# A change to a kernel

A Trainium2 kernel in raw Bass. Each change is traced through the code before it is run; then its result is given, and at the end why.

## The inputs

From the reference program:

~~~python
D_MODEL = 1024
BATCH = 1
SEQ = 256
DEPTH = 2
CHUNK = 64
Q_BLOCK = 128
NORM_EPS = 1e-6
NEG_INF = -1e30
N_EVEN = (DEPTH + 1) // 2
N_ODD = DEPTH // 2
RWKV_HEAD_DIM = 64
RWKV_WIDTH = D_MODEL // 2
RWKV_HEADS = RWKV_WIDTH // RWKV_HEAD_DIM
DECAY_LORA = 64
ICLR_LORA = 64
GATE_LORA = 160
RWKV_GN_EPS = 1e-5 * RWKV_HEAD_DIM
RWKV_SPLITS = (RWKV_WIDTH, 2 * RWKV_WIDTH, 3 * RWKV_WIDTH,
               3 * RWKV_WIDTH + DECAY_LORA, 3 * RWKV_WIDTH + DECAY_LORA + ICLR_LORA)
RWKV_COLS = 3 * RWKV_WIDTH + DECAY_LORA + ICLR_LORA + GATE_LORA
S5_WIDTH = D_MODEL - RWKV_WIDTH
S5_GROUP = 16
S5_GROUPS = S5_WIDTH // S5_GROUP
S5_STATE = 64
S5_DT_MIN = 1e-3
S5_DT_MAX = 1e-1
IN_COLS = RWKV_COLS + S5_WIDTH
MIX_WIDTH = RWKV_WIDTH + S5_WIDTH
DIFF_HEAD_DIM = 64
DIFF_V_DIM = 2 * DIFF_HEAD_DIM
DIFF_HEADS = D_MODEL // DIFF_V_DIM
DIFF_WIDTH = DIFF_HEADS * DIFF_V_DIM
MEM_LEN = 256
MEM_HEADS = 4
MEM_HEAD_DIM = D_MODEL // MEM_HEADS
D_FF = 2816
N_EXPERTS = 8
TOP_K = 2
def setup_inputs(seed=0):
    out = dict(first_inputs(seed))
    for name, value in second_inputs(seed + 1).items():
        if name != "x":
            out[name + "_2"] = value
    return out
def setup_inputs(seed=0):
    import zlib
    import numpy as np
    out = dict(_drawn_inputs(seed))
    spreads = {}
    factors = {'norm_xattn': 4.277,
     'norm_mem': 3.4,
     'xa_q_gain': 3.645,
     'xa_k_gain': 3.684,
     'rw_k_k': 7.463,
     's5_lam_re': 200.0,
     's5_b_glu': 2.719,
     'da_lam_q1': 25.817,
     'q_norm_2': 3.664,
     'conv_b_2': 5.832,
     'da_q_gain': 4.366,
     'da_k_gain': 4.727,
     'da_lam_k2': 4.632,
     'da_sub_gain': 4.121,
     'moe_b_router': 16.68}
    for name, (base, spread) in spreads.items():
        noise = np.random.default_rng([zlib.crc32(name.encode()), seed]).standard_normal(out[name].shape)
        drawn = base * np.exp(spread * noise) if base else spread * noise
        out[name] = jnp.asarray(drawn.astype(out[name].dtype))
    for name, factor in factors.items():
        out[name] = (out[name] * factor).astype(out[name].dtype)
    return out
~~~

## The kernel

This version passes the check below. Parts that the changes do not touch are left out, as marked.

~~~python
from contextlib import ExitStack
import numpy as np
import concourse.bass as bass
from concourse import mybir
F32 = mybir.dt.float32
F32R = mybir.dt.float32r
ALU = mybir.AluOpType
ACT = mybir.ActivationFunctionType
AX_X = mybir.AxisListType.X
P = 128
T = 256
TT = T // P
D = 1024
DT = D // P
# ... lines 15 to 20 left out
N_EXPERTS = 8
# ... lines 22 to 25 left out
SPLITS = 3
# ... lines 27 to 47 left out
    c["slots"] = np.tile(np.arange(T, dtype=f), (P, 1))
# ... lines 49 to 52 left out
    rows = [strict, upto, folded, -upto]
    half = np.arange(64)
# ... lines 55 to 58 left out
    rows.append(np.tile(np.eye(64, dtype=f), (2, 1)))
    c["chunk_masks"] = np.concatenate(rows, 1)
    half = 16
# ... lines 62 to 80 left out
        self.sem, self.base, self.total = sem, 0, 0
    def tick(self, n=1):
        self.total += n
        return n
    def at(self, n):
        return self.base + n
class Chunk:
    def __init__(self, slot, use, src, dst, pos):
        self.slot, self.use, self.src, self.dst, self.pos = slot, use, src, dst, pos
        self.release = None
def build(nc, ins, out, stop):
    with ExitStack() as ctx:
# ... lines 93 to 95 left out
        def sig(name):
            if name not in signals:
                signals[name] = Signal(ctx.enter_context(nc.semaphore(name)))
            return signals[name]
# ... lines 100 to 105 left out
        ident = sb("ident", P)
        ones = sb("ones", P)
        half_ones = sb("half_ones", P)
        SCRATCH = 33600
        scratch = sb("scratch", SCRATCH)
# ... lines 111 to 113 left out
        bank = [both[:, 0], both[:, 1]]
# ... lines 115 to 119 left out
        def take(*shape):
            n = int(np.prod(shape))
            v = scratch[:, used[0]:used[0] + n]
            used[0] += n
            assert used[0] <= SCRATCH, used[0]
            names = " ".join(f"a{k}" for k in range(len(shape)))
            if len(shape) == 1:
                return v
            return v.rearrange(f"p ({names}) -> p {names}", **{f"a{k}": shape[k] for k in range(len(shape))})
# ... lines 129 to 138 left out
        tiles_done = sig("tiles_done")
        landed = [sig(f"landed{i}") for i in range(RING)]
        phases = [0]
        block = ctx.enter_context(nc.Block())
# ... lines 143 to 147 left out
                def _(eng):
                    eng.drain().then_inc(fence.sem, 1)
                    eng.wait_ge(fence.sem, n)
# ... lines 151 to 177 left out
        def need(pe, c):
            pe.wait_ge(landed[c.slot].sem, 16 * (c.use + 1))
# ... lines 180 to 182 left out
            return pe.matmul(dst, l[1], r[0], start=False, stop=last_, skip_group_check=True)
        def ordered(eng, s, ins_):
# ... lines 185 to 190 stand in the diff
        def vec(name, src, n, w=P, rep=1):
            COLS[name] = at[0]
            for q in range(rep):
                loads.append((at[0], n, q * w, w, src))
# ... lines 195 to 220 left out
        at[0] = 2 * P
# ... lines 222 to 226 left out
        for a, n, off, w, src in loads:
# ... lines 228 to 238 left out
        NORM_AT = OP_AT - 5 * T - 8
# ... lines 240 to 245 left out
        x_col = scratch[:, NORM_AT + 2 * T:NORM_AT + 2 * T + 8]
        x_sum = scratch[:, NORM_AT + 2 * T + 8:NORM_AT + 3 * T + 8]
        x_sq = scratch[:, NORM_AT + 3 * T + 8:NORM_AT + 5 * T + 8].rearrange("p (a b) -> p a b", a=2)
        def rebase():
            for s in signals.values():
                s.base = s.total
        class Weights:
# ... lines 253 to 287 left out
            def need(self, pe, n):
                pe.wait_ge(self.rest.sem, n + 1)
        weights = Weights()
        evicted = sig("tiles_evicted")
        tile_no = [0]
        flow = {}
        x_hi, x_lo, x_squared, x_gathered = sig("x_hi"), sig("x_lo"), sig("x_squared"), sig("x_gathered")
        x_summed, x_rooted, h_new = sig("x_summed"), sig("x_rooted"), sig("h_new")
        def next_bank(pe):
            n = tile_no[0]
            tile_no[0] += 1
            if n >= 4:
                pe.wait_ge(evicted.sem, n - 3)
            return bank[n % 4]
        def tile3(pe, c, a, x, ready=None):
# ... lines 303 to 313 left out
        def wide_rows(pe, c, half, banks, x, between=None):
# ... lines 315 to 318 left out
            for t in range(TT):
# ... lines 320 to 324 left out
                if half or t:
                    mm.then_inc(tiles_done.sem, tiles_done.tick())
                    marks.append(tiles_done.total)
                if t == 0 and between is not None:
                    between(pe)
            weights.done[c] = tiles_done.total
            return marks
# ... lines 332 to 342 stand in the diff
                    pool.tensor_tensor(x_sum, x_sum, x_sq[:, n % 2], ALU.add).then_inc(x_gathered.sem, x_gathered.tick())
        def carry_hi(act, n, gain, plain, parts=x_parts):
            act.activation(x_plain[:, n] if plain else parts[:, 0, n], h[:, n], ACT.Copy, scale=gain(n))\
               .then_inc(x_hi.sem, x_hi.tick())
        def carry_square(act, n):
            if n >= 3:
                act.wait_ge(x_gathered.sem, x_gathered.at(n - 2))
            act.activation(x_sq[:, n % 2] if n else x_sum, h[:, n], ACT.Square).then_inc(x_squared.sem, x_squared.tick())
        def carry_lo(dve, n, gain, plain, parts=x_parts):
            if not plain:
                dve.wait_ge(x_hi.sem, x_hi.at(n + 1))
                dve.scalar_tensor_tensor(out=parts[:, 1, n], in0=h[:, n], scalar=gain(n),
                                         in1=parts[:, 0, n].bitcast(F32), op0=ALU.mult, op1=ALU.subtract)\
                   .then_inc(x_lo.sem, x_lo.tick())
        def sum_x(pe, full=True, rows=False):
            pe.wait_ge(x_gathered.sem, flow["gathered"])
            if full:
                mm = pe.matmul(bank[7][:, 0:T], ones[:], x_sum, start=True, stop=True)
            for t in range(TT if rows else 0):
                mm = pe.matmul(bank[7][:, T + 2 * t:T + 2 * t + 2], x_sum[:, t * P:(t + 1) * P], ones[:, 0:2], start=True,
                               stop=True)
            mm.then_inc(x_summed.sem, x_summed.tick())
        def root_x(act, full=True, rows=False, load=False):
            if load:
                act.preload_act_table_set(LN_EXP)
            act.wait_ge(x_summed.sem, x_summed.at(1))
# ... lines 369 to 380 left out
        def out_share(pe, c0, n, b, ks, ready):
            w, a = weights.view(c0 + n // 2), n % 2 * P
            for k in ks:
                pe.wait_ge(*ready(k))
                mm = three(pe, b[:, 0:T], [v[:, k, a:a + P] for v in w], [o_parts[:, i, k] for i in range(2)], k == 0, k == DT - 1)
            if ks[-1] == DT - 1:
# ... lines 387 to 393 stand in the diff
                first = begun[0]
            @block.tensor
            def _(pe):
                if begun:
                    banks = [begun[1]] + [next_bank(pe) for _ in range(3)]
                    weights.need(pe, c0 + 1)
                    out_share(pe, c0, 0, banks[0], (EARLY,), ready)
# ... lines 401 to 409 left out
            def _(dve):
                for n in range(DT):
                    dve.wait_ge(tiles_done.sem, marks[n])
                    dve.tensor_tensor(h[:, n], bank[(first + n) % 4][:, 0:T], h[:, n], ALU.add)\
                       .then_inc(evicted.sem, evicted.tick())
# ... lines 415 to 421 left out
            def _(act):
                for n in range(DT):
                    act.wait_ge(evicted.sem, first + n + 1)
                    carry_hi(act, n, gain, plain)
                    carry_square(act, n)
                    if n == 0 and early is not None:
# ... lines 428 to 434 stand in the diff
                for b in range(4):
                    dve.wait_ge(tiles_done.sem, made[b])
                    dve.tensor_tensor(h[:, 2 * b:2 * b + 2], banks[b][:, :].rearrange("p (a b) -> p a b", a=2),
                                      h[:, 2 * b:2 * b + 2], ALU.add).then_inc(h_new.sem, h_new.tick())
                    if b < 3 and used_up[b] is not None:
                        weights.lower(dve, used_up[b])
                    for q in range(2):
                        carry_lo(dve, 2 * b + q, gain, False)
                weights.lower(dve, used_up[3])
            @block.scalar
            def _(act):
                for b in range(4):
                    if b < 3 and used_up[b] is not None:
                        weights.upper(act, used_up[b])
                    act.wait_ge(h_new.sem, h_new.at(b + 1))
                    for q in range(2):
                        carry_hi(act, 2 * b + q, gain, False)
                    for q in range(2):
                        carry_square(act, 2 * b + q)
                weights.upper(act, used_up[3])
            gather_squares()
        def setup():
# ... lines 457 to 460 left out
            tables = take(5, P)
# ... lines 462 to 464 left out
            consts_in, rows_in, memory_in = sig("consts_in"), sig("rows_in"), sig("memory_in")
            vectors_in, late_in = sig("vectors_in"), sig("late_vectors_in")
            early, late = [c for c in pieces if c[0] < 2 * P], [c for c in pieces if c[0] >= 2 * P]
            turned, moved, cleared = sig("turned"), sig("moved"), sig("cleared")
            @block.gpsimd
            def _(pool):
                pool.memset(tables, 0.0).then_inc(cleared.sem, cleared.tick())
                pool.memset(ones[:], 1.0).then_inc(cleared.sem, cleared.tick())
                for c, v in ((EPS_COL, EPS), (ZERO_COL, 0.0), (GN_COL, 1e-5 * 64), (RS_COL, 9 * LN2), (ONE_COL, 1.0)):
                    pool.memset(misc[:, c:c + 1], v).then_inc(cleared.sem, cleared.tick())
            @block.sync
            def _(sp):
                sp.wait_ge(cleared.sem, cleared.at(1))
                for a, n, off, w, src in early:
                    sp.dma_start(tables[a % P:a % P + n, a // P, off:off + w], src)\
                      .then_inc(vectors_in.sem, vectors_in.tick(16))
# ... lines 481 to 535 left out
            def _(dve):
                for i, dst in enumerate((h, memn)):
                    for m in range(DT):
                        n = i * DT + m
                        dve.wait_ge(turned.sem, turned.at(n + 1))
                        dve.tensor_copy(dst[:, m], bank[n % 4][:, 0:T]).then_inc(dve_own.sem, dve_own.tick())
                for n in range(5):
                    dve.wait_ge(turned.sem, turned.at(2 * DT + n + 1))
                    dve.tensor_copy(col[:, n * P:(n + 1) * P], bank[(4 + n) % 8][:, 0:P])
# ... lines 545 to 548 left out
        EARLY = 5
        def attend(items, last, on=None, meanwhile=None):
# ... lines 551 to 556 left out
            if on is not None:
                o_sq, o_log, o_root = x_sq, x_log, x_root
            scored, soft_in, raised, weighed = sig("scored"), sig("soft_in"), sig("raised"), sig("weighed")
            turned, moved, mixed, stored = sig("turned"), sig("moved"), sig("mixed"), sig("out_copied")
            o_squared, o_summed, o_rooted, o_normed = (sig(n) for n in ("squared", "summed", "rooted", "normed"))
            o_hi, o_lo = sig("parts_hi"), sig("parts_lo")
            N = len(items)
            tail = 0 if on is None else 6
            tiles_before = tile_no[0]
            def head(i, lag):
                hd, odd = divmod(i - lag, 2)
                return hd if on is not None and not odd and 0 <= hd < N // 2 else None
# ... lines 569 to 571 left out
            def _(pe):
                for i in range(N + 3 + tail):
# ... lines 574 to 587 left out
                    if 2 <= i < N + 2:
# ... lines 589 to 595 left out
                        mm.then_inc(turned.sem, turned.tick())
                    if 3 <= i < N + 3:
# ... lines 598 to 600 left out
                        if j >= 2:
                            pe.wait_ge(stored.sem, stored.at(j - 1))
                        base, rows, vals, _ = items[j]["out"]
                        for m, val in enumerate(vals):
                            for kt in range(kts):
                                mm = pe.matmul(bank[6 + j % 2][base:base + rows, m * P:(m + 1) * P], val(kt),
                                               pt[:, j % 3, kt], start=kt == 0, stop=kt == kts - 1)
# ... lines 608 to 618 stand in the diff
                    if i < N:
                        nk = items[i]["nk"]
# ... lines 621 to 645 left out
                    if 4 <= i < N + 4:
                        j = i - 4
                        base, rows, vals, dst = items[j]["out"]
# ... lines 649 to 668 left out
            def _(act):
                for i in range(N + 2 + tail):
                    if i < N:
                        nk = items[i]["nk"]
                        for c in range(C):
                            act.wait_ge(soft_in.sem, soft_in.at(C * i + c + 1))
                            if i >= 4:
                                act.wait_ge(turned.sem, turned.at(i - 3))
# ... lines 677 to 679 left out
                    if 2 <= i < N + 2:
                        j = i - 2
                        nk = items[j]["nk"]
                        act.wait_ge(turned.sem, turned.at(j + 1))
                        if j >= 3:
                            act.wait_ge(mixed.sem, mixed.at(j - 2))
# ... lines 686 to 699 stand in the diff
                        ordered(act, act_own, act.activation(o_log, bank[3][:, 0:T], ACT.Ln, scale=1.0 / P,
                                                             bias=misc[:, EPS_COL:EPS_COL + 1]))
# ... lines 702 to 704 left out
            return (stored.sem, stored.base) if on is None else (o_lo.sem, o_lo.base)
        def cross_attention(l, plan_, memory=None):
            rebase()
# ... lines 708 to 714 left out
            if memory:
                buckets, table, future, vec_ = take(384), take(6), take(384), take(384)
                consts_in, boarded = sig("consts_in"), sig("bias_boarded")
# ... lines 718 to 723 left out
            heads = [[2 * i, 2 * i + 1] for i in range(4)]
            G = 4 if memory else 8
            N = 2 * G + (0 if memory else 4)
            first, marks = tile_no[0], []
            squared, summed, rooted, normed = sig("squared"), sig("summed"), sig("rooted"), sig("normed")
            m_hi, m_lo, cleared = sig("parts_hi"), sig("parts_lo"), sig("cleared")
# ... lines 730 to 734 left out
            def gain(n):
                return colv("xa_q_gain" if n < 8 else "xa_k_gain", 1, 2 * l + n % 2)
            @block.gpsimd
            def _(pool):
                pool.memset(no_bias, 0.0).then_inc(cleared.sem, cleared.tick())
# ... lines 740 to 856 left out
        def up_and_down(xp, acts, c0, free, ready, after=None, wide=False, begin=None, emptied=None,
                        by_token=None):
# ... lines 859 to 993 left out
            def _(pool):
                for i in range(0, FT, 2):
                    for j in (i, i + 1):
                        pool.wait_ge(gated.sem, gated.at(j + 1))
                        if j >= 2:
                            pool.wait_ge(multiplied.sem, multiplied.at(j - 1))
                        pool.tensor_tensor(sgr[:, j % 2], sg[:, j % 2], x_root, ALU.mult)\
                            .then_inc(widened.sem, widened.tick())
                    for j in (i, i + 1):
                        rest_of_act(pool, j, prod, acts)
# ... lines 1004 to 1025 left out
        def load_const(dst, name, where=None):
            s_ = sig("consts_in")
            @block.scalar
            def _(act):
                act.dma_start(dst, ins[name]).then_inc(s_.sem, s_.tick(16))
        def diff_mixer(plan_):
# ... lines 1032 to 1038 left out
            lam_ready, summed_lam, consts_in = sig("lam_ready"), sig("summed_lam"), sig("consts_in")
            squared, summed, rooted, normed = sig("squared"), sig("summed"), sig("rooted"), sig("normed")
            cleared = sig("cleared")
            load_const(distance, "c_distance")
            ready, first, marks = x_ready(), tile_no[0], []
            N, LAM_AT = 2 * DT + 4, 4
            @block.gpsimd
            def _(pool):
                pool.memset(kz, 0.0).then_inc(cleared.sem, cleared.tick())
                pool.wait_ge(consts_in.sem, consts_in.at(16))
                for hd in range(DT):
                    pool.tensor_scalar(bias[:, hd], distance, -8.0 * 2.0 ** (-8.0 * (hd + 1) / DT), None, ALU.mult)\
                        .then_inc(cleared.sem, cleared.tick())
# ... lines 1052 to 1106 left out
            def _(dve):
# ... lines 1108 to 1128 left out
                for n in range(N):
# ... lines 1130 to 1142 left out
                    i_.then_inc(evicted.sem, evicted.tick())
# ... lines 1144 to 1152 left out
                dve.wait_ge(cleared.sem, cleared.at(1 + DT))
            items = []
            for hd in range(DT):
                for qt in range(TT):
                    qs, nk = slice(qt * P, (qt + 1) * P), (qt + 1) * P
                    items.append({
                        "nk": nk, "scale": 0.125, "ready": (normed.sem, normed.at(DT)),
                        "comps": [([(q[:, hd, qs], kz[:, hd, c, 0:nk])], bias[:, hd, T - nk:T]) for c in range(2)],
# ... lines 1161 to 1172 stand in the diff
        def together3(pe, specs, x, ready, between=None):
            banks = [next_bank(pe) for _ in specs]
            for c in sorted({c for c, _ in specs}):
                weights.need(pe, c)
            marks = []
            for k in range(DT):
                if k == DT - 1 and between is not None:
# ... lines 1180 to 1189 left out
        def enter(gain, first_chunk):
            arrived, carried = sig("moe_h_back"), x_lo.total - DT
            rebase()
            @block.scalar
            def _(act):
                for n in range(DT):
                    act.wait_ge(arrived.sem, n // 2 + 1)
                    carry_hi(act, n, gain, False)
                    carry_square(act, n)
                weights.upper(act, first_chunk + 2)
            @block.vector
            def _(dve):
                weights.lower(dve, first_chunk + 2)
# ... lines 1203 to 1232 left out
        def down_sums(made, y, upper=None, lower=None, load=True):
# ... lines 1234 to 1250 left out
            def _(dve):
                for b in range(3):
                    if b:
                        dve.wait_ge(x_squared.sem, x_squared.at(b + 1))
                        if b > 1:
                            dve.wait_ge(x_gathered.sem, x_gathered.at(b - 1))
                        dve.tensor_tensor(pairs[0], pairs[0], pairs[b], ALU.add)\
                           .then_inc(x_gathered.sem, x_gathered.tick())
# ... lines 1259 to 1261 left out
            def _(pe):
                pe.wait_ge(x_gathered.sem, x_gathered.at(2))
                for q in range(2):
                    pe.matmul(sums, ones[:], y[:, q], start=q == 0, stop=False)
                pe.wait_ge(x_squared.sem, x_squared.at(4))
# ... lines 1267 to 1272 stand in the diff
            def _(dve):
                dve.wait_ge(x_rooted.sem, root)
                for n in range(DT + 2):
                    if n < DT:
                        dve.scalar_tensor_tensor(out=y[:, n], in0=src(n) if src else y[:, n], scalar=post(n), in1=x_root, op0=ALU.mult,
                                                 op1=ALU.mult).then_inc(scaled.sem, scaled.tick())
                    m = 0 if n == 0 else n - 1
                    if n != 1 and m < DT:
                        dve.wait_ge(scaled.sem, scaled.at(m + 1))
# ... lines 1282 to 1294 left out
            def _(dve):
                weights.lower(dve, left)
            @block.scalar
            def _(act):
                for n in range(DT):
                    act.wait_ge(added.sem, added.at(n + 1))
                    carry_hi(act, n, gain, False)
                    carry_square(act, n)
                weights.upper(act, left)
# ... lines 1304 to 1310 left out
            def _(dve):
                weights.lower(dve, left + 1)
                weights.lower(dve, left + 2)
            @block.scalar
            def _(act):
                for n in range(DT):
                    act.wait_ge(added.sem, added.at(n + 1))
                    carry_hi(act, n, gain, False, x_first)
                    carry_square(act, n)
                weights.upper(act, left + 1)
                weights.upper(act, left + 2)
# ... lines 1322 to 1340 left out
        def hybrid(l, plan_, wide):
# ... lines 1342 to 1354 left out
            o_rows = take(TT, D)
# ... lines 1356 to 1365 left out
            consts_in, cleared = sig("consts_in"), sig("cleared")
# ... lines 1367 to 1369 left out
            def _(act):
                act.dma_start(row_f, ins["b_f_2"][l:l + 1].to_broadcast([P, 6])).then_inc(consts_in.sem, consts_in.tick(16))
# ... lines 1372 to 1381 left out
            c_, f_, a_ = plan_["c"], plan_["f"], plan_["a"]
# ... lines 1383 to 1393 left out
            base = evicted.total
# ... lines 1395 to 1397 left out
            def _(pool):
                pool.wait_ge(evicted.sem, base + place["kr", 0] + 1)
                pool.memset(spread, 0.0).then_inc(cleared.sem, cleared.tick())
# ... lines 1401 to 1585 left out
            for m in range(DT):
                for qt in range(TT):
                    qs, nk = slice(qt * P, (qt + 1) * P), (qt + 1) * P
                    heads = []
# ... lines 1590 to 1599 left out
            stored = attend_rows(pairs, used_up[order[-1]] + SPLITS, o_rows, (normed.sem, normed.at(4)), first_out)
            release(0)
            return lambda k_: (stored[0], stored[1] + k_ + 1)
        def attend_rows(pairs, last, o_rows, ready, begin):
# ... lines 1604 to 1607 left out
            turned, moved, mixed, stored, inverted = sig("turned"), sig("moved"), sig("mixed"), sig("out_copied"), sig("inverted")
            o_turned, o_hi, o_lo = sig("o_turned"), sig("parts_hi"), sig("parts_lo")
            N, t0 = len(pairs), tile_no[0]
            def o_bank(m):
                return bank[(t0 + (3 if m < DT - 1 else 1)) % 4]
# ... lines 1613 to 1615 left out
            def weighed(n):
                return bank[6 + n % 2][:, 0:130].rearrange("p (q c) -> p q c", q=2)
# ... lines 1618 to 1623 stand in the diff
                for n in range(N + 7):
                    if n < 3:
                        pe.wait_ge(evicted.sem, t0 - 2 if n < 2 else t0)
                    if n < N:
                        if n >= 3:
                            pe.wait_ge(soft_in.sem, soft_in.at(2 * n - 4))
# ... lines 1630 to 1635 stand in the diff
                        pe.wait_ge(raised.sem, raised.at(2 * j + 2))
                        if j >= 2:
                            pe.wait_ge(moved.sem, moved.at(j - 1))
                        for q in range(2):
                            for kt in range(kts):
                                i = q * kts + kt
                                mm = pe.transpose(bank[4 + j % 2][:, i * P:(i + 1) * P], p[:, j % 3, q, kt * P:(kt + 1) * P],
                                                  ident[:])
                        mm.then_inc(turned.sem, turned.tick())
                    if 3 <= n < N + 3:
# ... lines 1646 to 1648 left out
                        if j >= 2:
                            pe.wait_ge(stored.sem, stored.at(j - 1))
                        for q, (_, _, _, val) in enumerate(pairs[j][2]):
                            for kt in range(kts):
                                mm = pe.matmul(weighed(j)[:, q], pt[:, j % 2, q * kts + kt], val[:, kt], start=kt == 0,
                                               stop=kt == kts - 1)
                        mm.then_inc(mixed.sem, mixed.tick())
# ... lines 1656 to 1670 stand in the diff
                    dve.wait_ge(o_hi.sem, o_hi.at(m + 1))
                    dve.tensor_tensor(o_parts[:, 1, m], o_bank(m)[:, 0:T], o_parts[:, 0, m].bitcast(F32), ALU.subtract)\
                       .then_inc(o_lo.sem, o_lo.tick())
# ... lines 1674 to 1726 left out
        def conv_ffn(l, plan_, gain, x_first):
# ... lines 1728 to 1738 left out
            scaled, normed = sig("y_scaled"), sig("normed")
# ... lines 1740 to 1745 left out
            def free(pe, n):
# ... lines 1747 to 1761 left out
                                       "ready": lambda k: (x_lo.sem, x_lo.at(k + 1))},
# ... lines 1763 to 1853 left out
            def _(pool):
                for i in range(FT):
                    rest_of_act(pool, i, prod, acts)
# ... lines 1857 to 1889 left out
            def _(pool):
                for t in range(TT):
                    pool.wait_ge(squared.sem, squared.at(2 * t + 1))
                    pool.tensor_scalar(eps[:, t:t + 1], sums[:, 2 * t:2 * t + 1], EPS, None, ALU.add)\
                        .then_inc(based.sem, based.tick())
# ... lines 1895 to 1917 left out
            def _(act):
                store(act, 2)
                act.wait_ge(stored.sem, stored.at(64))
# ... lines 1921 to 2118 left out
            def _(pool):
                pool.memset(wide, 0.0).then_inc(zeroed.sem, zeroed.tick())
                pool.memset(ct[:, 0:2], 0.0).then_inc(zeroed.sem, zeroed.tick())
                for t in range(DT):
                    pool.wait_ge(k_rooted.sem, k_rooted.at(t // 4 + 1))
                    pool.tensor_tensor(k0[:, t], k0[:, t], krs[:, t // 2], ALU.mult).then_inc(k_normed.sem, k_normed.tick())
# ... lines 2125 to 2205 left out
                def o(i_):
                    ordered(dve, dve_own, i_)
# ... lines 2208 to 2317 left out
        def rwkv(y, v0, mixed, late, plan_):
            kept, room, zone, (r, k, v, lo), lw, om, w = mixed
            memg, v_last = late
            H, CH = 8, T // P
# ... lines 2322 to 2336 left out
            def _(pool):
                pool.memset(resets, 1.0).then_inc(reset_in.sem, reset_in.tick())
                pool.wait_ge(reset_in.sem, reset_in.at(1))
                pool.memset(resets.rearrange("p j (c t) -> p j c t", c=CH)[:, :, :, 0:1], 0.0)\
                    .then_inc(reset_in.sem, reset_in.tick())
# ... lines 2342 to 2465 left out
                def o(i_):
                    ordered(dve, dve_own, i_)
# ... lines 2468 to 2740 left out
            def _(dve):
                def o(i_):
                    ordered(dve, dve_own, i_)
# ... lines 2744 to 2774 left out
                for n in range(LV * NG + 1):
# ... lines 2776 to 2781 left out
                    if n >= 1:
                        k_ = n - 1
# ... lines 2784 to 2900 left out
        def moe(c0, o_ready, gain, gain_next):
            release(0)
            E = N_EXPERTS
            mark, xt_at = used[0], used[0]
            xt_parts = [take_parts("xt_hi", TT, D),
# ... lines 2906 to 2912 stand in the diff
            count, crowd = take(E), take(E)
# ... lines 2914 to 2945 stand in the diff
                pe.matmul(bank[7][:, E:TT * E], ones[:], pick[:, 0], start=False, stop=True, skip_group_check=True)\
                  .then_inc(placed.sem, placed.tick())
                for t in range(TT):
                    mm = pe.matmul(bank[6][:, 0:E], ones[:], pick[:, t], start=t == 0, stop=t == TT - 1)
                mm.then_inc(placed.sem, placed.tick())
            @block.scalar
# ... lines 2952 to 2962 stand in the diff
                def o(i_):
                    ordered(dve, dve_own, i_)
                def wide(v_):
# ... lines 2966 to 2989 stand in the diff
                o(dve.tensor_tensor(gates, one, wide(top[:, 5]), ALU.mult))
                o(dve.tensor_tensor(two, two, wide(top[:, 6]), ALU.mult))
                o(dve.tensor_tensor(gates, gates, two, ALU.add))
                rows_root = x_col[:, 0:4].rearrange("p (t two) -> p t two", two=2)[:, :, 0:1]
                o(dve.tensor_tensor(scaled_gates, gates, rows_root.to_broadcast([P, TT, E]), ALU.mult))
                for q in range(2):
                    dve.tensor_copy(choice[:, :, q, 1:2], rows_root)
                dve.wait_ge(placed.sem, placed.at(1))
                dve.tensor_copy(place, bank[7][:, 0:TT * E].rearrange("p (t e) -> p t e", t=TT))\
                   .then_inc(counted.sem, counted.tick())
# ... lines 3000 to 3045 left out
            gathered, fetched, tokens_lo, gate_in, gate_out, done = (
# ... lines 3047 to 3384 left out
            def dve_fast(dve):
# ... lines 3386 to 3438 left out
                for half in range(2):
                    wait(dve, y_out, E - 1, half + 1)
                    c_ = slice(half * 512, (half + 1) * 512)
                    dve.tensor_tensor(ye_parts[:, 1, c_], bank[4 + half][:, :], ye_parts[:, 0, c_].bitcast(F32), ALU.subtract)\
                       .then_inc(y_last.sem, 1)
                for b in range(4):
                    add_back(E, b, bank[(6, 7, 4, 5)[b]][:, :], b - 3, h_back)
# ... lines 3446 to 3448 left out
                for n in (DT - 2, DT - 1):
# ... lines 3450 to 3455 stand in the diff
                gather(pe, 1, FREE)
                pair_wait(pe, fetched, 0, 1)
                shares(pe, FIRST_HI[0])
                pe.wait_ge(crowd_known.sem, crowd_known.at(1))
# ... lines 3460 to 3467 left out
            def _(act):
                act.wait_ge(turned.sem, turned.at(4))
# ... lines 3470 to 3472 left out
                act.wait_ge(crowd_known.sem, crowd_known.at(1))
# ... lines 3474 to 3483 left out
            def _(dve):
                dve.wait_ge(counted.sem, counted.at(1))
                make_slots(dve, 0)
                dve.wait_ge(counted.sem, counted.at(2))
# ... lines 3488 to 3497 stand in the diff
                with dve.If(many == 0):
                    dve_fast(dve)
                with dve.Else():
                    dve.wait_ge(weights_hi.sem, weights_hi.base + 2)
                    pair_wait(dve, gathered, 0, 9)
                    with dve.Fori(0, E) as e:
# ... lines 3504 to 3525 left out
        ready = cross_attention(0, {"q": p_["q0"]}, (k0, v0))
        out_and_carry(p_["o0"], ready, lambda n: colv("norm_ffn", 1, n))
        swiglu(p_, lambda n: colv("norm_mix", 1, DT + n))
        begun, ready = diff_mixer(p_)
        out_and_carry(p_["da_o"], ready, lambda n: colv("norm_xattn", 1, DT + n), begun=begun)
        ready = cross_attention(1, {"q": p_["q1"], "k": p_["kv1"], "v": p_["kv1"] + 4})
        plans = moe(p_["o1"], ready, lambda n: colv("norm_ffn", 1, DT + n), lambda n: colv("ln_mix_pre_2", 1, n))
        enter(lambda n: colv("ln_mix_pre_2", 1, n), plans[0]["c"])
        for l, p_ in enumerate(plans):
# ... lines 3535 to 3542 left out
            gain = lambda n, l=l: colv("ln_ffn_pre_2", 1, l * DT + n)
# ... lines 3544 to 3582 left out
~~~

## The check

Each version is built for the chip and then run in the instruction-level simulator with its race detector on. The run must end, and the outputs must be finite and agree with the reference within bounds. A version can fail by a data race, a semaphore race, a deadlock, NaN or inf, wrong values, a read of memory that it has not written, or a refusal by the build. The simulator fills memory that was never written with NaN and refuses most reads of bytes that still belong to an earlier tile.

## Change 1, to the kernel above

~~~diff
--- before.py
+++ after.py
@@ -185,6 +185,9 @@
             ins_.then_inc(s.sem, s.tick())
             eng.wait_ge(s.sem, s.total)
         act_own, dve_own = sig("act_own"), sig("dve_own")
+        def stay_on(pe, b, count):
+            for _ in range(count):
+                pe.matmul(bank[b][:, 0:P], ones[:], ones[:], start=True, stop=True)
         COLS = {}
         loads = []
         at = [0]
@@ -332,11 +335,11 @@
         def x_ready():
             base = flow["x_lo"]
             return lambda k: (x_lo.sem, base + k + 1)
-        def gather_squares():
-            flow["x_hi"], flow["x_lo"], flow["gathered"] = x_hi.base, x_lo.base, x_gathered.base + DT - 1
+        def gather_squares(count=DT):
+            flow["x_hi"], flow["x_lo"], flow["gathered"] = x_hi.base, x_lo.base, x_gathered.base + count - 1
             @block.gpsimd
             def _(pool):
-                for n in range(1, DT):
+                for n in range(1, count):
                     pool.wait_ge(x_squared.sem, x_squared.at(n + 1))
                     if n > 1:
                         pool.wait_ge(x_gathered.sem, x_gathered.at(n - 1))
@@ -387,7 +390,7 @@
                 mm.then_inc(tiles_done.sem, tiles_done.tick())
                 weights.done[c0 + n // 2] = tiles_done.total
                 return tiles_done.total
-        def out_and_carry(c0, ready, gain, plain=False, early=None, begun=None):
+        def out_and_carry(c0, ready, gain, plain=False, early=None, begun=None, last_square=True):
             rebase()
             marks, first = [], tile_no[0]
             if begun:
@@ -428,7 +431,7 @@
                         early(act)
                     if n % 2:
                         weights.upper(act, c0 + n // 2 + SPLITS)
-            gather_squares()
+            gather_squares(DT if last_square else DT - 1)
         def pairs_and_carry(made, banks, gain, used_up):
             @block.vector
             def _(dve):
@@ -608,11 +611,11 @@
                         mm.then_inc(mixed.sem, mixed.tick())
                     hd = head(i, 7)
                     if hd is not None:
-                        if hd == N // 2 - 1:
-                            meanwhile(pe, (o_lo.sem, o_lo.base))
                         pe.wait_ge(o_squared.sem, o_squared.at(hd + 1))
                         pe.matmul(bank[3][:, 0:T], ones[:], o_sq[:, hd % 2], start=True, stop=True)\
                           .then_inc(o_summed.sem, o_summed.tick())
+                        if hd >= N // 2 - 2:
+                            meanwhile(pe, (o_lo.sem, o_lo.base), range(EARLY - 1) if hd < N // 2 - 1 else (EARLY - 1,))
             @block.vector
             def _(dve):
                 for i in range(N + 4 + tail):
@@ -686,14 +689,14 @@
                         act.activation(pt[:, j % 3, 0:nk // P],
                                        bank[4 + j % 2][:, 0:nk].rearrange("p (a b) -> p a b", b=P),
                                        ACT.Copy).then_inc(moved.sem, moved.tick())
+                    hd = head(i, 6)
+                    if hd is not None:
+                        act.wait_ge(stored.sem, stored.at(2 * hd + 2))
+                        act.activation(o_sq[:, hd % 2], on[:, hd % 4], ACT.Square).then_inc(o_squared.sem, o_squared.tick())
                     hd = head(i, 8)
                     if hd is not None:
                         act.wait_ge(o_normed.sem, o_normed.at(hd + 1))
                         act.activation(o_parts[:, 0, hd], on[:, hd % 4], ACT.Copy).then_inc(o_hi.sem, o_hi.tick())
-                    hd = head(i, 6)
-                    if hd is not None:
-                        act.wait_ge(stored.sem, stored.at(2 * hd + 2))
-                        act.activation(o_sq[:, hd % 2], on[:, hd % 4], ACT.Square).then_inc(o_squared.sem, o_squared.tick())
                     hd = head(i, 7)
                     if hd is not None:
                         act.wait_ge(o_summed.sem, o_summed.at(hd + 1))
@@ -1161,12 +1164,13 @@
                         "out": (0, P, [lambda kt_, m=hd: v[:, kt_, m * P:(m + 1) * P]], on[:, hd % 4:hd % 4 + 1, qs])})
             release(XP_AT)
             begun = []
-            def first_heads(pe, o_done):
+            def first_heads(pe, o_done, heads):
                 c0 = plan_["da_o"]
-                begun.append(tile_no[0])
-                begun.append(next_bank(pe))
-                weights.need(pe, c0)
-                out_share(pe, c0, 0, begun[1], range(EARLY), lambda k_: (o_done[0], o_done[1] + k_ + 1))
+                if not begun:
+                    begun.append(tile_no[0])
+                    begun.append(next_bank(pe))
+                    weights.need(pe, c0)
+                out_share(pe, c0, 0, begun[1], heads, lambda k_: (o_done[0], o_done[1] + k_ + 1))
             stored = attend(items, chunk_of(N - 1) + SPLITS, on, first_heads)
             release(0)
             return begun, lambda k_: (stored[0], stored[1] + k_ + 1)
@@ -1267,6 +1271,7 @@
                 for q in range(2):
                     mm = pe.matmul(sums, ones[:], y[:, 6 + q], start=False, stop=q == 1)
                 mm.then_inc(x_summed.sem, x_summed.tick())
+                stay_on(pe, (tile_no[0] + 1) % 4, 13)
         def add_y(y, root, post, after, src=None):
             added, scaled = sig("h_added"), sig("y_scaled")
             @block.vector
@@ -1618,6 +1623,13 @@
             def whole(n, lag):
                 m = n - lag
                 return m // 2 if m % 2 == 0 and 0 <= m // 2 < DT else None
+            def turn_o(pe, m):
+                pe.wait_ge(stored.sem, stored.at(2 * m + 2))
+                if 0 < m < DT - 1:
+                    pe.wait_ge(o_lo.sem, o_lo.at(m))
+                for t in range(TT):
+                    mm = pe.transpose(o_bank(m)[:, t * P:(t + 1) * P], o_rows[:, t, m * P:(m + 1) * P], ident[:])
+                mm.then_inc(o_turned.sem, o_turned.tick())
             @block.tensor
             def _(pe):
                 pe.wait_ge(*ready)
@@ -1630,6 +1642,9 @@
                         for q, ((l, r), _, _, _) in enumerate(pairs[n][2]):
                             mm = pe.matmul(scores(n, q), l, r, start=True, stop=True)
                         mm.then_inc(scored.sem, scored.tick())
+                    m = whole(n, 6)
+                    if m is not None and m < DT - 2:
+                        turn_o(pe, m)
                     if 2 <= n < N + 2:
                         j = n - 2
                         kts = pairs[j][1] + 1
@@ -1656,15 +1671,10 @@
                         if j == N - 2:
                             begin(pe, range(1), (o_lo.sem, o_lo.base))
                     m = whole(n, 5)
-                    if m is not None:
+                    if m is not None and m >= DT - 2:
                         if m == DT - 1:
                             begin(pe, range(1, 3), (o_lo.sem, o_lo.base))
-                        pe.wait_ge(stored.sem, stored.at(2 * m + 2))
-                        if 0 < m < DT - 1:
-                            pe.wait_ge(o_lo.sem, o_lo.at(m))
-                        for t in range(TT):
-                            mm = pe.transpose(o_bank(m)[:, t * P:(t + 1) * P], o_rows[:, t, m * P:(m + 1) * P], ident[:])
-                        mm.then_inc(o_turned.sem, o_turned.tick())
+                        turn_o(pe, m)
                 begin(pe, range(3, DT - 1), (o_lo.sem, o_lo.base))
             def rest_of_o(dve, m):
                 if m is not None:
@@ -2906,7 +2916,7 @@
                         nc.alloc_sbuf_tensor_at("xt_lo", [P, TT, D], F32R, offset=memn_at)]
             minus = take_parts("minus", P)
             slots, before = take(T), take(P)
-            wr, lg, row_b = take(DT, E), take(TT, E), take(E)
+            lg, row_b = take(TT, E), take(E)
             eq, one, two, two_l = (take(TT, E) for _ in range(4))
             pick, gates, place, scaled_gates = (take(TT, E) for _ in range(4))
             choice, share = take(TT, 2, 2), take(2, 2)
@@ -2914,32 +2924,59 @@
             top = take(8, TT)
             routing = used[0]
             x, row_l = x_plain, take(E)
+            wr, by_expert, pick_expert, restart = take(DT, 32), take(T), take(E), take(TT, E)
             assert used[0] <= NORM_AT
-            consts_in = sig("consts_in")
+            consts_in, cleared, gathered_rows = sig("consts_in"), sig("cleared"), sig("rows_in")
             def tables(act):
-                for dst, name in ((wr, "router_view"), (row_b[0:1], "moe_b_router"), (before, "c_before"), (slots, "c_slots")):
+                act.wait_ge(cleared.sem, cleared.at(1))
+                for dst, name in ((wr[:, :, 0:E], "router_view"), (row_b[0:1], "moe_b_router"), (before, "c_before"), (slots, "c_slots")):
                     act.dma_start(dst, ins[name]).then_inc(consts_in.sem, consts_in.tick(16))
-            out_and_carry(c0, o_ready, gain, True, tables)
+            def router(pe, ks):
+                for k in ks:
+                    mm = pe.matmul(bank[4][32 * (k % 4):32 * (k % 4) + 32, 0:T], wr[:, k], x[:, k], start=k < 4, stop=k >= 4,
+                                   tile_position=(0, 32 * (k % 4)))
+                return mm
+            rebase()
+            @block.gpsimd
+            def _(pool):
+                pool.memset(wr, 0.0).then_inc(cleared.sem, cleared.tick())
+            out_and_carry(c0, o_ready, gain, True, tables, last_square=False)
+            all_squares, free = x_squared.total, tile_no[0]
+            turned, copied, routed, chosen, placed = (sig(n) for n in ("turned", "copied", "routed", "chosen", "placed"))
+            rested, crowd_known, counted = sig("scaled"), sig("moe_crowd"), sig("moe_counted")
             arrived = flow["x_hi"]
             rebase()
-            turned, copied, routed, chosen, placed = (sig(n) for n in ("turned", "copied", "routed", "chosen", "placed"))
-            rested, crowd_known, counted = sig("scaled"), sig("moe_crowd"), sig("moe_counted")
             @block.tensor
             def _(pe):
+                def turns(n):
+                    half, t = divmod(n, 2)
+                    for m in range(4):
+                        mm = pe.transpose(bank[(free + n) % 4][:, m * P:(m + 1) * P], x[:, 4 * half + m, t * P:(t + 1) * P],
+                                          ident[:])
+                    mm.then_inc(turned.sem, turned.tick())
                 pe.wait_ge(consts_in.sem, consts_in.total)
-                pe.matmul(bank[6][:, 0:E], ones[0:1, :], row_b[0:1, :], start=True, stop=True)
-                for k in range(DT):
-                    pe.wait_ge(x_hi.sem, arrived + k + 1)
-                    for t in range(TT):
-                        mm = pe.matmul(bank[4 + t][:, 0:E], x[:, k, t * P:(t + 1) * P], wr[:, k], start=k == 0,
-                                       stop=k == DT - 1)
+                pe.matmul(bank[5][:, TT * E:(TT + 1) * E], ones[0:1, :], row_b[0:1, :], start=True, stop=True)
+                pe.wait_ge(x_hi.sem, arrived + 4)
+                router(pe, range(4))
+                for n in range(2):
+                    turns(n)
+                pe.wait_ge(x_hi.sem, arrived + DT)
+                router(pe, range(4, DT)).then_inc(routed.sem, routed.tick())
+                pe.wait_ge(x_gathered.sem, flow["gathered"])
+                pe.wait_ge(x_squared.sem, all_squares)
+                for t in range(TT):
+                    for q, src in enumerate((x_sum, x_sq[:, (DT - 1) % 2])):
+                        mm = pe.matmul(bank[7][:, T + 2 * t:T + 2 * t + 2], src[:, t * P:(t + 1) * P], ones[:, 0:2],
+                                       start=q == 0, stop=q == 1)
+                mm.then_inc(x_summed.sem, x_summed.tick())
+                pe.wait_ge(gathered_rows.sem, gathered_rows.at(1))
+                for t in range(TT):
+                    mm = pe.matmul(bank[5][:, t * E:(t + 1) * E], by_expert[:, t * P:(t + 1) * P], pick_expert, start=True,
+                                   stop=True)
                 mm.then_inc(routed.sem, routed.tick())
-                sum_x(pe, full=False, rows=True)
-                for n in range(4):
-                    t, half = divmod(n, 2)
-                    for m in range(4):
-                        mm = pe.transpose(bank[n][:, m * P:(m + 1) * P], x[:, 4 * half + m, t * P:(t + 1) * P], ident[:])
-                    mm.then_inc(turned.sem, turned.tick())
+                for n in range(2, 4):
+                    turns(n)
+                stay_on(pe, 6, 8)
                 pe.wait_ge(chosen.sem, chosen.at(1))
                 picks = pick.rearrange("p t e -> p (t e)")
                 pe.matmul(bank[7][:, 0:TT * E], before, picks, start=True, stop=False, skip_group_check=True)
@@ -2952,11 +2989,11 @@
             def _(act):
                 root_x(act, full=False, rows=True)
                 for n in range(4):
-                    t, half = divmod(n, 2)
+                    half, t = divmod(n, 2)
                     act.wait_ge(turned.sem, turned.at(n + 1))
-                    act.activation(xt_parts[0][:, t, half * 512:(half + 1) * 512], bank[n][:, :], ACT.Copy)\
+                    act.activation(xt_parts[0][:, t, half * 512:(half + 1) * 512], bank[(free + n) % 4][:, :], ACT.Copy)\
                        .then_inc(copied.sem, copied.tick())
-                act.wait_ge(chosen.sem, chosen.at(1))
+                act.wait_ge(chosen.sem, chosen.at(2))
                 act.activation(top[:, 3], top[:, 2], ACT.Exp).then_inc(chosen.sem, chosen.tick())
             @block.vector
             def _(dve):
@@ -2966,24 +3003,29 @@
                     return v_[:, :, None].to_broadcast([P, TT, E])
                 def first_of(hit, src, dst):
                     o(dve.tensor_tensor(eq, src, wide(hit), ALU.is_equal))
-                    for t in range(TT):
-                        o(dve.tensor_tensor_scan(two_l[:, t], ones[:, 0:E], eq[:, t], 0.0, ALU.mult, ALU.add))
+                    o(dve.tensor_tensor_scan(two_l.rearrange("p t e -> p (t e)"), restart.rearrange("p t e -> p (t e)"),
+                                             eq.rearrange("p t e -> p (t e)"), 0.0, ALU.mult, ALU.add))
                     o(dve.scalar_tensor_tensor(out=dst, in0=two_l, scalar=1.0, in1=eq, op0=ALU.is_le, op1=ALU.mult))
                 dve.tensor_scalar(minus[:], ident[:], -1.0, None, ALU.mult)
+                dve.memset(restart, 1.0)
+                o(dve.memset(restart[:, 1:TT, 0:1], 0.0))
+                o(dve.tensor_reduce(pick_expert, ident[:].rearrange("p (q e) -> p e q", q=4)[:, 0:E], AX_X, ALU.add))
                 dve.wait_ge(routed.sem, routed.at(1))
-                o(dve.tensor_copy(row_l, bank[6][:, 0:E]))
+                dve.tensor_copy(by_expert, bank[4][:, 0:T]).then_inc(gathered_rows.sem, gathered_rows.tick())
+                dve.wait_ge(routed.sem, routed.at(2))
+                o(dve.tensor_copy(row_l, bank[5][:, TT * E:(TT + 1) * E]))
                 dve.wait_ge(x_rooted.sem, x_rooted.at(1))
                 for t in range(TT):
-                    o(dve.scalar_tensor_tensor(out=lg[:, t], in0=bank[4 + t][:, 0:E], scalar=x_col[:, 2 * t:2 * t + 1],
+                    o(dve.scalar_tensor_tensor(out=lg[:, t], in0=bank[5][:, t * E:(t + 1) * E], scalar=x_col[:, 2 * t:2 * t + 1],
                                                in1=row_l, op0=ALU.mult, op1=ALU.add))
                 o(dve.tensor_reduce(top[:, 0], lg, AX_X, ALU.max))
                 first_of(top[:, 0], lg, one)
                 o(dve.scalar_tensor_tensor(out=lg, in0=one, scalar=MASKED, in1=lg, op0=ALU.mult, op1=ALU.add))
                 o(dve.tensor_reduce(top[:, 1], lg, AX_X, ALU.max))
                 first_of(top[:, 1], lg, two)
-                o(dve.tensor_tensor(top[:, 2], top[:, 1], top[:, 0], ALU.subtract))
                 dve.tensor_tensor(pick, one, two, ALU.add).then_inc(chosen.sem, chosen.tick())
-                dve.wait_ge(chosen.sem, chosen.at(2))
+                dve.tensor_tensor(top[:, 2], top[:, 1], top[:, 0], ALU.subtract).then_inc(chosen.sem, chosen.tick())
+                dve.wait_ge(chosen.sem, chosen.at(3))
                 o(dve.tensor_scalar(top[:, 4], top[:, 3], 1.0, None, ALU.add))
                 o(dve.reciprocal(top[:, 5], top[:, 4]))
                 o(dve.tensor_tensor(top[:, 6], top[:, 3], top[:, 5], ALU.mult))
@@ -3450,6 +3492,7 @@
                     carry_rest(dve, n)
             @block.tensor
             def _(pe):
+                stay_on(pe, 4, 4)
                 pair_wait(pe, one_hot, 0, 1)
                 gather(pe, 0, FIRST_HI, True)
                 pe.wait_ge(rested.sem, rested.at(4))
@@ -3488,10 +3531,10 @@
                 ordered(dve, dve_own, dve.tensor_reduce(crowd[:, 1:2], count, AX_X, ALU.max))
                 dve.tensor_copy(crowd[:, 0:1].bitcast(mybir.dt.int32), crowd[:, 1:2]).then_inc(crowd_known.sem, crowd_known.tick())
                 for n in range(4):
-                    t, half = divmod(n, 2)
+                    half, t = divmod(n, 2)
                     c_ = slice(half * 512, (half + 1) * 512)
                     dve.wait_ge(copied.sem, copied.at(n + 1))
-                    dve.tensor_tensor(xt_parts[1][:, t, c_], bank[n][:, :], xt_parts[0][:, t, c_].bitcast(F32), ALU.subtract)\
+                    dve.tensor_tensor(xt_parts[1][:, t, c_], bank[(free + n) % 4][:, :], xt_parts[0][:, t, c_].bitcast(F32), ALU.subtract)\
                        .then_inc(rested.sem, rested.tick())
                 dve.wait_ge(crowd_known.sem, crowd_known.at(1))
                 many = crowded(dve)
~~~

### Trace

1. The hunks, in order.
 - `stay_on`: new helper, `count` matmuls of `ones` by `ones` into `bank[b][:, 0:P]`, no wait and no increment.
 - `gather_squares(count)`, `out_and_carry(..., last_square)`: `x_gathered` counts, `x_sq`, `x_sum`.
 - `attend` PE: `meanwhile` is called twice, after the sum matmul in bank 3. `attend` ACT: the lag-6 square moves before the lag-8 copy.
 - `first_heads`: takes a range of heads; uses `begun`.
 - `down_sums`: 13 filler matmuls into `bank[(tile_no[0] + 1) % 4]`.
 - `attend_rows`: transposes through `turn_o`, at lag 6 for m < 6 and lag 5 for the last two.
 - `moe` buffers: `wr` becomes `take(DT, 32)`, plus `by_expert`, `pick_expert`, `restart`; a Pool memset of `wr` on `cleared`; a wait in `tables`.
 - `moe` PE/ACT/DVE: router in bank 4 by column tiles, second product in bank 5, sums in bank 7, turns in `bank[(free + n) % 4]`, `routed`, `rows_in`, `chosen`.
 - Later `moe`: `stay_on(pe, 4, 4)` and the new half/t order.

2. `gather_squares(DT - 1)`. Pool runs n = 1..6, so 6 increments, and `flow["gathered"]` is base + 6: consistent. ACT's `carry_square` for n = 7 waits `x_gathered.at(5)`; square 5, the previous holder of `x_sq[:, 1]`, has then been gathered. PE reads `x_sq[:, (DT - 1) % 2]`, slot 1, after `x_squared` reaches `all_squares`, the total after all eight squares. Closed.

3. `attend` tail. With N = 16, `head(i, 7)` gives hd = 6 and 7 for the two `meanwhile` calls, with heads 0..3 and then 4. Can the first call wait on something that needs later PE work? At hd = 6 the PE is at i = 19; head 3's sum was issued at i = 13. The DVE tail for `o_lo` is left out, but heads 0 to 3 need only sums already issued. At hd = 7, head 4's sum (i = 15) is also behind. `begun` is empty only at the first call, so one bank is taken. The ACT swap puts square hd + 1 before copy hd; slot `hd % 2` was read two heads earlier by a sum whose result has passed through `o_summed`, which ACT waits on at lag 7 in the preceding trips. Closed on the printed lines.

4. `attend_rows`. `turn_o(m)` for 0 < m < 7 waits `o_lo.at(m)`. At m = 5 the lag-6 trip is n = 16; at m = 6 the lag-5 trip is n = 17. The order of m stays 0..7, and no index is lost or repeated. The DVE lines that drain `o_bank` are partly left out; the `o_lo` wait covers reuse of the shared bank.

5. Filler in `down_sums`. By `next_bank`'s numbering the filler bank is that of tile `tile_no - 3`. Might it still be read by `add_y`, whose `in0=src(n) if src else y[:, n]` may name banks? The callers and `made` banks are left out, so this stays open. It is reached only after or outside the MoE lines considered next, or in parts not printed.

6. The memset and its wait, in build order. The code is
 `rebase()`
 `pool.memset(wr, 0.0).then_inc(cleared.sem, cleared.tick())`
 `out_and_carry(c0, o_ready, gain, True, tables, last_square=False)`.
 Let `cleared.total` be B on arrival. The first `rebase()` runs `s.base = s.total` for every signal, so base is B. The memset's `tick()` makes total B + 1. Are block bodies run at once? `begun` is filled inside a tensor-block body and tested by `if begun:` in the next call, and `free = tile_no[0]` relies on counts made in bodies. So they run at once.

7. `out_and_carry` itself starts with `rebase()`. Every signal in `signals` is included, and `sig("cleared")` returns the stored object. So `cleared.base` becomes B + 1. Only after that does the scalar body, at n = 0, reach `early(act)`, which is `tables`: `act.wait_ge(cleared.sem, cleared.at(1))`. `at` returns `self.base + n`, so the wait is for B + 2. The memset brings the semaphore to B + 1.

8. Can another increment supply B + 2? Pool's next printed work is `gather_squares`, whose n = 1 trip waits `x_squared.at(2)`. ACT does square 1 only after the `tables` call that is stuck. So Pool stops before any later memset on `cleared`. The PE can finish the output tiles only as far as its banks and weights allow; the DMAs for its later `pe.wait_ge(consts_in.sem, consts_in.total)` come after the stuck wait on ACT's queue. DVE can add its first tiles into `h`, and its later wait `routed.at(1)` needs the PE. No printed code on SP increments `cleared`. The wait closes a cycle, ACT on `cleared` and Pool on ACT's squares, with PE and DVE held behind it. The Trainium skill's hang page lists an unsatisfiable semaphore wait as a usual cause of a kernel-level hang.

9. Is the memset also early against the attention's data? It has no wait, and `wr` lies in scratch after `release(0)`; formerly the DMAs into this region were issued only after the first output tile. If Pool is idle during attention, the memset could overwrite bytes that the PE still reads. The attention's buffer offsets, `release` and the fence's call sites are left out, so a race here is possible but not shown.

10. Remaining MoE, briefly.
 - Column tiles: outputs start at partitions 0, 32, 64, 96 with `tile_position=(0, 32j)`, matching the skill's column-tile rule; `wr[:, k]` has 32 columns. Chunks 4..7 accumulate onto 0..3 per quadrant, each quadrant having its own `start`; the skill's zero region is bank × quadrant.
 - `pick_expert` sums four 32-wide slices of the identity, 8 columns of each, so it picks rows 32q + e, and the second product sums the four partials.
 - Bank 5's bias at columns 16:24 survives the later `start`, which clears bits and not data.
 - `by_expert` is copied from bank 4 after `routed.at(1)`, and PE waits `gathered_rows.at(1)` before using it; this also orders `stay_on(pe, 4, 4)` behind that read.
 - `restart` is zero at [1, 0], so one scan over 16 elements restarts at the second token tile. The unordered first memset of `restart` precedes a memset of a subset on DVE; the writes go down one engine in order, with a wait after the second.
 - `chosen` counts 1 (`pick`), 2 (`top[:, 2]`), 3 (ACT's exp): consistent. `routed` reaches 2: consistent.
 - The half/t swap is made alike in the PE turns, the ACT copies and the DVE remainders.

11. Weighing. Certain on every schedule: ACT waits for `cleared` at B + 2 when only B + 1 is ever reached, because `out_and_carry` rebases between the increment and the wait. Possible only: the unguarded memset racing with attention data, and the filler bank in `down_sums`. The forecast is that the run stops inside the MoE's output projection, with ACT waiting in `tables` and the other engines waiting behind it.

Verdict before the run: it deadlocks (chance of passing: 3 in 100).

### Result

The version failed with a data race.

~~~text
RaceCondition: Single-core race (core 0)
WRITE(scratch) without proper synchronization with prior op WRITE(scratch) which is Pool instruction #109, but this WRITE is only synchronized with Pool instructions through #107.
Prior Instruction I-8934 :  PL Memset out=[dt.float32@scratch_set+2764:[[33600, 128], [1, 256]]] mode=Const constant=0  update:S[cleared]++1
Current Instruction I-8633 : DVE TensorCopy wait:S[tiles_done]>=151 out=[dt.float32@scratch_set+2560:[[33600, 128], [1, 256]]] in=[dt.float32@bank23_set:[[1024, 128], [1, 256]]]  update:S[tiles_evicted]++1
~~~

## Trying a fix

Step 9: Pool's `wr` memset at 2764 to 3019 overlaps 52 columns of the earlier I-8633's 2560 to 2815, unordered. Waiting for the first output eviction orders it. Step 7's rebased wait needs `cleared.total`. Overlapping `restart` writes and `turns`' reuse of unevicted banks also need waits.

~~~diff
--- before.py
+++ after.py
@@ -2929,5 +2929,5 @@
             consts_in, cleared, gathered_rows = sig("consts_in"), sig("cleared"), sig("rows_in")
             def tables(act):
-                act.wait_ge(cleared.sem, cleared.at(1))
+                act.wait_ge(cleared.sem, cleared.total)
                 for dst, name in ((wr[:, :, 0:E], "router_view"), (row_b[0:1], "moe_b_router"), (before, "c_before"), (slots, "c_slots")):
                     act.dma_start(dst, ins[name]).then_inc(consts_in.sem, consts_in.tick(16))
@@ -2940,4 +2940,5 @@
             @block.gpsimd
             def _(pool):
+                pool.wait_ge(evicted.sem, tile_no[0] + 1)
                 pool.memset(wr, 0.0).then_inc(cleared.sem, cleared.tick())
             out_and_carry(c0, o_ready, gain, True, tables, last_square=False)
@@ -2951,4 +2952,5 @@
                 def turns(n):
                     half, t = divmod(n, 2)
+                    pe.wait_ge(evicted.sem, free + n - 3)
                     for m in range(4):
                         mm = pe.transpose(bank[(free + n) % 4][:, m * P:(m + 1) * P], x[:, 4 * half + m, t * P:(t + 1) * P],
@@ -3008,5 +3010,5 @@
                     o(dve.scalar_tensor_tensor(out=dst, in0=two_l, scalar=1.0, in1=eq, op0=ALU.is_le, op1=ALU.mult))
                 dve.tensor_scalar(minus[:], ident[:], -1.0, None, ALU.mult)
-                dve.memset(restart, 1.0)
+                o(dve.memset(restart, 1.0))
                 o(dve.memset(restart[:, 1:TT, 0:1], 0.0))
                 o(dve.tensor_reduce(pick_expert, ident[:].rearrange("p (q e) -> p e q", q=4)[:, 0:E], AX_X, ALU.add))
~~~

The first eviction follows a matmul over all eight heads, so Pool's memset follows the attention's uses of scratch, and `cleared.total` names the memset's own increment. The eviction counts in `turns` end at `free`, which DVE reaches without the later PE work, so no cycle arises. The main risks are the filler bank in `down_sums`, whose readers are left out, and the column-tile or filler matmuls in the simulator. Chance of passing: 66 in 100.

The patched version passed the check.

The run passed: the race is gone, and no hang showed. It proves no hunk alone, and nothing was run on a chip. The forecast's "all eight heads" is false: `MEM_HEADS` is 4; the matmul covers eight chunks. "Earlier I-8633" holds in build order; the message lists the memset first. That all attention uses of scratch precede it is likely, from left-out lines. The patch cures, giving up the memset's overlap with attention; waits in `turns` 2 and 3 are redundant.

## Why change 1 failed

The deciding rule, that unsynchronized engines sharing memory are a real hazard, is from the Trainium skill's architecture page. Before the change, the first writes that the printed lines make into the routing tables, the DMAs of `tables`, stood behind `act.wait_ge(evicted.sem, first + n + 1)`. A chip could be harmed: a memset between the copy and its reader zeroes attention data. In the reported order only `wr`'s padding columns keep stale data; the DMAs rewrite `0:E`, and `pick_expert` drops the padding's rows.

The trace in hindsight. Step 9 found the unguarded memset, but named bytes that the PE still reads where the message names a DVE write, and left it as "possible but not shown"; step 11 put the hang first. What the weighing missed is time order: the memset can run as soon as Pool is free, during attention, while ACT reaches `tables` only after the first output tile.

The hang of steps 6 to 8 follows from the printed lines but was not run alone: two rebases make `cleared.at(1)` mean B + 2. The patched version waits for `cleared.total`, B + 1.

Step 10 has one gap and one unsupported close. It does not ask whether the banks of the `turns` are free: `x_hi` at `arrived + 4` proves only `free - 4` evictions, while the first two `turns` overwrite the banks of tiles `free - 4` and `free - 3`, which need counts of `free - 3` and `free - 2`. The patched version waits for those counts; the fault was not run alone. And "the writes go down one engine in order" for the overlapping `restart` memsets rests on queue order alone. The patched version puts a wait between them; no run shows whether it was needed.

The filler bank of step 5 stays open on the printed lines, though the patched version passed with it.

To carry over. When a change adds a clear of reused scratch on another engine, look for the wait that holds it behind the last users of those bytes, and rank a race there above a hang that can only come later.
